# A change to a kernel

A Trainium2 kernel in Tile. Each change is traced through the code before it is run; then its result is given, and at the end why.

## The inputs

From the reference program:

~~~python
D_MODEL = 2048
BATCH = 1
SEQ = 256
DEPTH = 1
CHUNK = 64
CONV_WIDTH = 1024
CONV_K = 3
SGU_WIDTH = 1024
SGU_HEADS = 8
SGU_HEAD_DIM = SGU_WIDTH // SGU_HEADS
SGU_BLOCK = 128
N_BRANCH = 2
IN_COLS = 3 * CONV_WIDTH + 2 * SGU_WIDTH + N_BRANCH * D_MODEL
N_GROUPS = 4
EXPERTS_PER_GROUP = 4
N_EXPERTS = N_GROUPS * EXPERTS_PER_GROUP
TOP_K_INNER = 2
D_EXPERT = D_MODEL // 4
EPS = 1e-6
kernel_name = 'hybrid_shortconv_sgu_hiermoe_block'
_drawn_inputs = setup_inputs
def setup_inputs(seed: int = 0) -> dict:
    key = jax.random.key(seed)
    ks = jax.random.split(key, 20)
    f32 = jnp.float32
    nrm = lambda k, shape, scale: jax.random.normal(k, shape, f32) * scale
    L = DEPTH
    return {
        'x': jax.random.normal(ks[0], (BATCH, SEQ, D_MODEL), f32),
        'norm_mix_g': 1.0 + nrm(ks[1], (L, D_MODEL), 0.02),
        'w_in': nrm(ks[2], (L, D_MODEL, IN_COLS), D_MODEL ** -0.5),
        'conv_w': nrm(ks[3], (L, CONV_K, CONV_WIDTH), CONV_K ** -0.5),
        'sgu_ln_g': 1.0 + nrm(ks[4], (L, SGU_WIDTH), 0.02),
        'sgu_ln_b': nrm(ks[5], (L, SGU_WIDTH), 0.02),
        'sgu_w_s': nrm(ks[6], (L, SGU_HEADS, SGU_BLOCK, SGU_BLOCK), SGU_BLOCK ** -0.5),
        'sgu_b_s': 1.0 + nrm(ks[7], (L, SGU_HEADS, SGU_BLOCK), 0.02),
        'w_up_conv': nrm(ks[8], (L, CONV_WIDTH, D_MODEL), CONV_WIDTH ** -0.5),
        'w_up_sgu': nrm(ks[9], (L, SGU_WIDTH, D_MODEL), SGU_WIDTH ** -0.5),
        'w_out': nrm(ks[10], (L, D_MODEL, D_MODEL), D_MODEL ** -0.5),
        'norm_ffn_g': 1.0 + nrm(ks[11], (L, D_MODEL), 0.02),
        'w_router_group': nrm(ks[12], (L, D_MODEL, N_GROUPS), D_MODEL ** -0.5),
        'b_router_group': nrm(ks[13], (L, N_GROUPS), 0.01),
        'w_router_expert': nrm(ks[14], (L, D_MODEL, N_EXPERTS), D_MODEL ** -0.5),
        'b_router_expert': nrm(ks[15], (L, N_EXPERTS), 0.01),
        'w_exp_gate': nrm(ks[16], (L, N_EXPERTS, D_MODEL, D_EXPERT), D_MODEL ** -0.5),
        'w_exp_up': nrm(ks[17], (L, N_EXPERTS, D_MODEL, D_EXPERT), D_MODEL ** -0.5),
        'w_exp_down': nrm(ks[18], (L, N_EXPERTS, D_EXPERT, D_MODEL), D_EXPERT ** -0.5),
        'norm_final_g': 1.0 + nrm(ks[19], (D_MODEL,), 0.02),
    }
def setup_inputs(seed=0):
    import zlib
    import numpy as np
    out = dict(_drawn_inputs(seed))
    spreads = {}
    factors = {'sgu_ln_g': 8.0,
     'sgu_ln_b': 8.0,
     'sgu_b_s': 5.62,
     'norm_ffn_g': 3.001,
     'b_router_group': 8.0,
     'b_router_expert': 8.0,
     'norm_final_g': 2.91}
    for name, (base, spread) in spreads.items():
        noise = np.random.default_rng([zlib.crc32(name.encode()), seed]).standard_normal(out[name].shape)
        drawn = base * np.exp(spread * noise) if base else spread * noise
        out[name] = __import__('jax').numpy.asarray(drawn.astype(out[name].dtype))
    for name, factor in factors.items():
        out[name] = (out[name] * factor).astype(out[name].dtype)
    return out
~~~

## The kernel

This version passes the check below. Parts that the changes do not touch are left out, as marked.

~~~python
from contextlib import ExitStack
import concourse.bass as bass
import concourse.tile as tile
from concourse import mybir
from concourse._compat import with_exitstack
from concourse.masks import make_identity
F32 = mybir.dt.float32
F32R = mybir.dt.float32r
I32 = mybir.dt.int32
AF = mybir.ActivationFunctionType
ALU = mybir.AluOpType
AX = mybir.AxisListType
P = 128
D = 2048
KD = D // P
NT = 2
S = NT * P
CW = 1024
SW = 1024
HEADS = 8
NG = 4
EPG = 4
NE = NG * EPG
DE = 512
SLOT = 64
CH = 512
EPS = 1e-6
# ... lines 28 to 34 left out
):
    nc = tc.nc
    PSUM = bass.MemoryType.PSUM
    pool = ctx.enter_context(tc.tile_pool(name="sb", bufs=1))
    ps = ctx.enter_context(tc.tile_pool(name="ps", bufs=2, space=PSUM))
    def t8(shape, dt, tag, bufs, name):
        return pool.tile(shape, dt, tag=tag, bufs=bufs, name=name)
    NRAW, NHI, NLO, NX8, NY8, NM4 = 6, 3, 3, 6, 4, 7
    BUFS = {"raw": NRAW, "x8": NX8, "y8": NY8}
    def raw_tile(tag="raw"):
        return t8([P, 4, CH], F32, tag, BUFS[tag], "raw")
    def x8(shape, dt, name):
        return t8(shape, dt, "x8", NX8, name)
    def y8(shape, dt, name):
        return t8(shape, dt, "y8", NY8, name)
    def m4(shape, dt, name):
        return t8(list(shape), dt, "m4", NM4, name)
    def k2(shape, dt, name):
        return t8(list(shape), dt, "k2", 2, name)
    def k1(shape, dt, name):
        return t8(list(shape), dt, "k1", 2, name)
    def acc():
        return ps.tile([P, CH], F32, tag="acc", bufs=4, name="acc")
    def tp():
        return ps.tile([P, CH], F32, tag="tp", bufs=2, name="tp")
    def tok():
        return ps.tile([P, CH], F32, tag="tok", bufs=2, name="tok")
    def f32(ap):
        return ap.bitcast(F32)
    prm = pool.tile([80, P], F32, name="prm")
    nc.scalar.dma_start(out=prm[0:16], in_=norm_mix_g[0].rearrange("(k p) -> k p", p=P))
    nc.scalar.dma_start(out=prm[16:40], in_=conv_w[0].rearrange("r (k p) -> (r k) p", p=P))
    nc.scalar.dma_start(out=prm[40:48], in_=sgu_b_s[0])
    nc.scalar.dma_start(out=prm[48:64], in_=norm_ffn_g[0].rearrange("(k p) -> k p", p=P))
    nc.scalar.dma_start(out=prm[64:80], in_=norm_final_g.rearrange("(k p) -> k p", p=P))
    xr = x[0].rearrange("(t p) d -> t p d", p=P)
    h = [pool.tile([P, D], F32, name=f"h{t}") for t in range(NT)]
    win = w_in[0]
    VC = 3 * CW + SW
    first = [raw_tile() for _ in range(4)]
    rows = win[:, VC:VC + CH].rearrange("(q a p) c -> q p a c", q=4, p=P)
    def load_x(q):
        cs = slice(q * CH, (q + 1) * CH)
        for t in range(NT):
            nc.sync.dma_start(out=h[t][:, cs], in_=xr[t][:, cs])
    load_x(0)
    for j in range(4):
        nc.sync.dma_start(out=first[0][:, j], in_=rows[0][:, j])
    for q in range(1, 4):
        load_x(q)
        nc.sync.dma_start(out=first[q], in_=rows[q])
    ident = pool.tile([P, P], F32, name="ident")
    make_identity(nc, ident)
    fold = pool.tile([P, SLOT], F32, name="fold")
    nc.gpsimd.tensor_tensor(fold, ident[:, 0:SLOT], ident[:, SLOT:P], op=ALU.add)
    one = pool.tile([P, 1], F32, name="one")
    nc.gpsimd.memset(one, 1.0)
    ones = one.to_broadcast([P, P])
    before = pool.tile([P, P], F32R, name="before")
    beforef = k2([P, P], F32, "beforef")
    nc.gpsimd.affine_select(out=beforef, in_=ones, pattern=[[1, P]], base=0, channel_multiplier=-1,
                            compare_op=ALU.is_gt, fill=0.0)
    nc.vector.tensor_copy(before, beforef)
    oner = pool.tile([P, 1], F32R, name="oner")
    nc.vector.tensor_copy(oner, one)
    iota1 = pool.tile([P, SLOT], F32, name="iota1")
    nc.gpsimd.iota(iota1, pattern=[[1, SLOT]], base=1, channel_multiplier=0,
                   allow_small_or_imprecise_dtypes=True)
    lower = pool.tile([P, 4, 4], F32, name="lower")
    nc.gpsimd.affine_select(out=lower, in_=one.unsqueeze(2).to_broadcast([P, 4, 4]),
                            pattern=[[1, 4], [-1, 4]], base=0, channel_multiplier=0,
                            compare_op=ALU.is_gt, fill=0.0)
    mhalf = pool.tile([P, NT], F32, name="mhalf")
    nc.gpsimd.memset(mhalf, -0.5)
    warm = k1([P, NT], F32, "warm")
    nc.scalar.activation(warm, mhalf, AF.Gelu_apprx_tanh)
    pps = tp()
    nc.tensor.transpose(pps[:, 0:64], prm[0:64], ident[0:64, 0:64])
    pT = pool.tile([P, 64], F32, name="pT")
    nc.vector.tensor_copy(pT, pps[:, 0:64])
    g_mix, cw, bs, g_ffn = pT[:, 0:16], pT[:, 16:40], pT[:, 40:48], pT[:, 48:64]
    def split(rw):
        out_ = []
        for i in range(2):
            hi = t8([P, 2, CH], F32R, "hi", NHI, "whi")
            lo = t8([P, 2, CH], F32R, "lo", NLO, "wlo")
            half = rw[:, 2 * i:2 * i + 2]
            nc.scalar.activation(hi, half, AF.Copy)
            nc.vector.tensor_sub(lo, half, f32(hi))
            out_.append((hi, lo))
        return out_
    def load(src, tag="raw"):
        rw = raw_tile(tag=tag)
        nc.sync.dma_start(out=rw, in_=src)
        return rw
    def step(a, rw, lhs, i, nk):
        for n, (hi, lo) in enumerate(split(rw)):
            k0 = 4 * i + 2 * n
            for j in range(2):
                for t in range(NT):
                    lh, ll = lhs(k0 + j, t)
                    nc.tensor.matmul(a[t], lh, hi[:, j], start=(k0 + j == 0), stop=False)
                    nc.tensor.matmul(a[t], ll, hi[:, j], start=False, stop=False)
            for t in range(NT):
                for j in range(2):
                    nc.tensor.matmul(a[t], lhs(k0 + j, t)[0], lo[:, j], start=False, stop=(k0 + j == nk - 1))
    def strip(w, c0, lhs, nk):
        a = [acc() for _ in range(NT)]
        for i in range(nk // 4):
            step(a, load(w[i * CH:(i + 1) * CH, c0:c0 + CH].rearrange("(a p) c -> p a c", p=P)), lhs, i, nk)
        return a
    def of(tiles):
        def get(k, t):
            q = tiles[k // 4]
            return q[:, k % 4, 0, t * P:(t + 1) * P], q[:, k % 4, 1, t * P:(t + 1) * P]
        return get
    xT = [x8([P, 4, 2, S], F32R, f"xT{i}") for i in range(4)]
    x_of = of(xT)
    ssq1 = pool.tile([P, NT, 4], F32, name="ssq1")
    r1 = pool.tile([P, NT], F32, name="r1")
    v0 = [acc() for _ in range(NT)]
    def turn(q):
        for k in range(4 * q, 4 * q + 4):
            if k % 2 == 0:
                pt = tp() if k % 4 == 0 else tok()
            o = (k % 2) * S
            for t in range(NT):
                nc.tensor.transpose(pt[:, o + t * P:o + (t + 1) * P], h[t][:, k * P:(k + 1) * P], ident)
            hi, lo = xT[q][:, k % 4, 0, :], xT[q][:, k % 4, 1, :]
            nc.scalar.activation(hi, pt[:, o:o + S], AF.Copy, scale=g_mix[:, k:k + 1])
            nc.vector.scalar_tensor_tensor(lo, pt[:, o:o + S], g_mix[:, k:k + 1], f32(hi),
                                           op0=ALU.mult, op1=ALU.subtract)
# ... lines 167 to 177 left out
    def rsqrt_mean(dst, ssq, n):
        nc.vector.tensor_scalar(dst, ssq, 1.0 / n, EPS, op0=ALU.mult, op1=ALU.add)
        nc.gpsimd.tensor_tensor(dst, dst, mhalf[:, 0:dst.shape[1]], op=ALU.pow)
    rsqrt_mean(r1, r1, D)
    def split_to(dst, k, src):
        hi, lo = dst[k // 4][:, k % 4, 0, :], dst[k // 4][:, k % 4, 1, :]
        nc.scalar.activation(hi, src, AF.Copy)
        nc.vector.tensor_sub(lo, src, f32(hi))
    def yh_tile(name):
        return y8([P, 4, 2, S], F32R, name)
# ... lines 188 to 195 left out
        pt = tp()
# ... lines 197 to 206 left out
    mv = pool.tile([P, NT, 2], F32, name="mv")
    rv = pool.tile([P, NT], F32, name="rv")
    for t in range(NT):
        st = pool.tile([P, 2, nc.vector.BN_STATS_DIM], F32, name=f"bn{t}")
# ... lines 211 to 278 left out
    gf_bc = [m4([P, 1024], F32, f"gf{q}") for q in range(2)]
    wr = pool.tile([P, KD, NG + NE], F32, name="wr")
    rb = pool.tile([P, NG + NE], F32, name="rb")
    ssq2 = pool.tile([P, NT, 4], F32, name="ssq2")
    def gates(s):
        g = []
        for n in range(2):
            a = strip(win, gc0 + n * D + s * CH, x_of, KD)
            gt_ = m4([P, NT, CH], F32, f"gate{n}_{s}")
            for t in range(NT):
                nc.scalar.activation(gt_[:, t, :], a[t], AF.Sigmoid, scale=r1[:, t:t + 1])
            g.append(gt_)
        return g
# ... lines 292 to 308 left out
    def out_rows(s, c, mT):
        cs = slice(c * CH, (c + 1) * CH)
        a = [acc() for _ in range(NT)]
        step(a, load(w_out[0, s * CH:(s + 1) * CH, cs].rearrange("(a p) c -> p a c", p=P)), of([mT]), 0, 4)
        for t in range(NT):
            nc.vector.tensor_add(h[t][:, cs], h[t][:, cs], a[t])
    def expert_side(c):
        cs = slice(c * CH, (c + 1) * CH)
        for q in range(2):
            pt = tp()
            for n in range(2):
                k = 4 * c + 2 * q + n
                for t in range(NT):
                    nc.tensor.transpose(pt[:, n * S + t * P:n * S + (t + 1) * P], h[t][:, k * P:(k + 1) * P], ident)
            hT = m4([P, 2, S], F32, "hT")
            if q:
                nc.vector.tensor_copy(hT.rearrange("p n s -> p (n s)"), pt)
            else:
                nc.scalar.copy(hT.rearrange("p n s -> p (n s)"), pt)
            for n in range(2):
                k = 4 * c + 2 * q + n
                nc.tensor.matmul(lg_ps[0:NG + NE, 0:S], wr[:, k, :], hT[:, n], start=(k == 0), stop=(k == KD - 1))
        for t in range(NT):
            jk = k2([P, CH], F32, "jk")
            nc.scalar.activation(jk, h[t][:, cs], AF.Square, accum_out=ssq2[:, t, c:c + 1])
    NATIVE, NATIVE_OUT, AHEAD, YAT, ONV = 6, 4, 2, 24, (1, 3)
    OWN = (8, 9, 10, 11, 12, 13, 14, 15)
    tiles = []
    for g in range(NG):
        old = [("down", g - 1, j, c) for c in range(4) for j in range(EPG)] if g else []
        own = [("down", g, 2 * q + j, c) for q in range(2) for c in range(4) for j in range(2)] if g == NG - 1 else []
        for j in range(EPG):
            for i in range(4):
                tiles += [("in", g, j, i, 0), ("in", g, j, i, 1)]
                if old:
                    tiles.append(old.pop(0))
                if own and 4 * j + i in OWN:
                    tiles.append(own.pop(0))
        tiles += own
    loaded = {}
    where = ["y8"] * 2 + ["x8"] * 4 + ["y8"] * 2 + ["raw"] * 6
    ring = ["y8"] * 4 + ["raw"] * 6
    while len(where) < len(tiles):
        if len(where) == YAT:
            ring = ["raw"] * 6
        ring.append(ring.pop(0))
        where.append(ring[-1])
    def fetch(n):
        if n in loaded:
            return
        kind, g, j, c = tiles[n][:4]
        e = g * EPG + j
        if kind == "in":
            src = (w_up if tiles[n][4] else w_gate)[0, e].rearrange("(a p) c -> p a c", p=P)[:, 4 * c:4 * c + 4, :]
        else:
            src = w_down[0, e].rearrange("(a p) c -> p a c", p=P)[:, :, c * CH:(c + 1) * CH]
        end = n == len(tiles) - 1
        rw = raw_tile(where[n])
        for a in range(0, 4, 2 if end else 4):
            b = a + (2 if end else 4)
            nc.sync.dma_start(out=rw[:, a:b], in_=src[:, a:b])
        loaded[n] = rw
    gs = gates(0)
    mT = merge(0, *gs)
    for s in range(1, 4):
        gs = gates(s)
        if s == 1:
# ... lines 376 to 378 left out
            nc.scalar.dma_start(out=wr[:, :, 0:NG], in_=w_rg[0].rearrange("(k p) g -> p k g", p=P))
            nc.scalar.dma_start(out=wr[:, :, NG:], in_=w_re[0].rearrange("(k p) g -> p k g", p=P))
            nc.scalar.dma_start(out=rb[:, 0:NG], in_=b_rg[0].partition_broadcast(P))
            nc.scalar.dma_start(out=rb[:, NG:], in_=b_re[0].partition_broadcast(P))
            nc.vector.tensor_mul(wr, wr, g_ffn.unsqueeze(2).to_broadcast([P, KD, NG + NE]))
        if s < 3:
            for c in range(4):
                out_rows(s - 1, c, mT)
            mT = merge(s, *gs)
        else:
            fetch(0)
            fetch(1)
            m3 = merge(s, *gs)
            for c in range(4):
                out_rows(s - 1, c, mT)
                fetch(c + 2)
    lg_ps = tok()
    for c in range(4):
        out_rows(3, c, m3)
        fetch(6 + c)
        expert_side(c)
    sm = pool.tile
    ss = sm([P, NT], F32, name="ss")
    nc.vector.reduce_sum(ss, ssq2, axis=AX.X)
    rgt = sm([P, NT, NE, 2], F32, name="rgt")
    r2 = sm([P, NT], F32, name="r2")
    rsqrt_mean(r2, ss, D)
    lg = sm([P, NT, NG + NE], F32, name="lg")
    lgT = k1([P, S], F32, "lgT")
    nc.vector.tensor_copy(lgT[0:NG + NE], lg_ps[0:NG + NE, 0:S])
    pt = tp()
    for t in range(NT):
        nc.tensor.transpose(pt[:, t * 32:t * 32 + NG + NE], lgT[0:NG + NE, t * P:(t + 1) * P],
                            ident[0:NG + NE, 0:NG + NE])
    for t in range(NT):
        nc.vector.scalar_tensor_tensor(lg[:, t, :], pt[:, t * 32:t * 32 + NG + NE], r2[:, t:t + 1], rb,
                                       op0=ALU.mult, op1=ALU.add)
    NS = NT * (1 + NG)
    lv = lg.rearrange("p t (s e) -> p (t s) e", e=4)
# ... lines 418 to 436 left out
    nc.vector.tensor_scalar(sel, rk5[:, :, 1:, :], 2.0, None, op0=ALU.is_lt)
    msk = sm([P, NT, NG, EPG], F32R, name="msk")
    nc.vector.tensor_mul(msk, sel, ohg.unsqueeze(3).to_broadcast([P, NT, NG, EPG]))
    mk = msk.rearrange("p t g e -> p t (g e)")
    pp = tp()
    nc.tensor.matmul(pp[:, 0:2 * NE], before, mk.rearrange("p t e -> p (t e)"), start=True, stop=False)
    nc.tensor.matmul(pp[:, NE:2 * NE], oner.to_broadcast([P, P]), mk[:, 0, :], start=False, stop=True)
    slot = sm([P, NT, NE], F32, name="slot")
    nc.vector.scalar_tensor_tensor(slot, pp[:, 0:2 * NE].rearrange("p (t e) -> p t e", t=NT), 1.0, f32(mk),
                                   op0=ALU.add, op1=ALU.mult)
    def one_hot(G, g, b0, b1):
        for t in range(NT):
            ins = nc.vector.tensor_tensor(
                G[:, t, :, b0:b1], iota1.unsqueeze(1).unsqueeze(1).to_broadcast([P, EPG, b1 - b0, SLOT]),
                slot[:, t, g * EPG:(g + 1) * EPG].unsqueeze(2).unsqueeze(3).to_broadcast([P, EPG, b1 - b0, SLOT]),
                op=ALU.is_equal)
        return ins
    G = m4([P, NT, EPG, 2, SLOT], F32, "G0")
    table_ins = one_hot(G, 0, 0, 1)
    one_hot(G, 0, 1, 2)
    es = sm([P, NT, NG, EPG], F32, name="es")
    nc.vector.tensor_mul(es, ex5[:, :, 1:, :], sel)
    den = sm([P, NT, NG], F32, name="den")
    nc.vector.reduce_sum(den, es, axis=AX.X)
    zg = sm([P, NT], F32, name="zg")
    nc.vector.reduce_sum(zg, ex5[:, :, 0, :], axis=AX.X)
    nc.vector.tensor_mul(den, den, zg.unsqueeze(2).to_broadcast([P, NT, NG]))
    nc.vector.reciprocal(den, den)
    nc.vector.tensor_mul(den, den, ohg)
    rg4 = rgt.rearrange("p t (g e) w -> p t g e w", g=NG)
    for t in range(NT):
        nc.vector.tensor_mul(rg4[:, t, :, :, 1], es[:, t], den[:, t].unsqueeze(2).to_broadcast([P, NG, EPG]))
        nc.vector.tensor_copy(rgt[:, t, :, 0], r2[:, t:t + 1].to_broadcast([P, NE]))
    pp = tp()
    nc.tensor.matmul(pp[:, 0:NE], oner.to_broadcast([P, P]), mk[:, 0, :], start=True, stop=False)
    nc.tensor.matmul(pp[:, 0:NE], oner.to_broadcast([P, P]), mk[:, 1, :], start=False, stop=True)
    cnt = sm([P, 1], F32, name="cnt")
    nc.vector.reduce_max(cnt, pp[:, 0:NE], axis=AX.X)
    cnti = sm([P, 1], I32, name="cnti")
    nc.vector.tensor_copy(cnti, cnt)
    def twice(G, t, j):
        G = G if G.dtype == F32 else f32(G)
        return G[:, t, j].rearrange("p b s -> p (b s)")
    def scatter_table(G, g):
        ST = m4([P, EPG, NT, P], F32R, f"ST{g}")
        for q in range(2):
            pt = tp()
            for j in range(2):
                for t in range(NT):
                    nc.tensor.transpose(pt[:, (2 * j + t) * P:(2 * j + t + 1) * P], twice(G, t, 2 * q + j), ident)
            nc.scalar.copy(ST[:, 2 * q:2 * q + 2].rearrange("p e t c -> p (e t c)"), pt)
        pr = tp()
        for e in range(EPG):
            for t in range(NT):
                nc.tensor.matmul(pr[:, 2 * e:2 * e + 2], twice(G, t, e), rgt[:, t, g * EPG + e, :],
                                 start=(t == 0), stop=(t == NT - 1))
        rs = t8([P, EPG, 2], F32, "rs", 2, "rs")
        nc.vector.tensor_copy(rs, pr[:, 0:2 * EPG].rearrange("p (e w) -> p e w", w=2))
        return ST, rs
    def rows_tile():
        return x8([P, 4, EPG, 2, SLOT], F32R, "xg")
    def gather_first(G, xq, q, e0, ne):
        nk = CH // (ne * SLOT)
        for a in range(0, 4, nk):
            pt = tok() if (q + a // nk) % 2 else tp()
            pv = pt.rearrange("p (k e s) -> p k e s", k=nk, e=ne)
            for n in range(nk):
                k = 4 * q + a + n
                for t in range(NT):
                    nc.tensor.matmul(pv[:, n], h[t][:, k * P:(k + 1) * P], G[:, t, e0:e0 + ne, 0, :],
                                     start=(t == 0), stop=(t == NT - 1))
            for n in range(nk):
                k = 4 * q + a + n
                hi, lo = xq[:, a + n, e0:e0 + ne, 0, :], xq[:, a + n, e0:e0 + ne, 1, :]
                nc.scalar.activation(hi, pv[:, n], AF.Copy, scale=g_ffn[:, k:k + 1])
                nc.vector.scalar_tensor_tensor(lo, pv[:, n], g_ffn[:, k:k + 1], f32(hi),
                                               op0=ALU.mult, op1=ALU.subtract)
    def both_parts(c):
        for t in range(NT):
            hg = k2([P, CH], F32, "hg")
            nc.gpsimd.tensor_mul(hg, h[t][:, c * CH:(c + 1) * CH], gf_bc[c // 2][:, (c % 2) * CH:(c % 2 + 1) * CH])
            nc.scalar.activation(hgH[t][:, c * CH:(c + 1) * CH], hg, AF.Copy)
            nc.vector.tensor_sub(hgL[t][:, c * CH:(c + 1) * CH], hg, f32(hgH[t][:, c * CH:(c + 1) * CH]))
    def gather(G, xq, q):
        for a in range(4):
            k = 4 * q + a
            pt = tp()
            pv = pt.rearrange("p (b e s) -> p b e s", b=2, e=EPG)
            for b, src in enumerate((hgH, hgL)):
                for t in range(NT):
                    nc.tensor.matmul(pv[:, b], src[t][:, k * P:(k + 1) * P], G[:, t, :, 0, :],
                                     start=(t == 0), stop=(t == NT - 1))
            if a in ONV:
                nc.vector.tensor_copy(xq[:, a], pv.rearrange("p b e s -> p e b s"))
            else:
                nc.scalar.activation(xq[:, a], pv.rearrange("p b e s -> p e b s"), AF.Copy)
    def product(dst, lhs, w, k0, nk):
        for n, parts in enumerate(w):
            for i, part in enumerate(parts):
                for j in range(4 // len(w)):
                    k = k0 + 2 * n + j
                    lh = lhs(k) if len(parts) == 2 else f32(lhs(k))
                    nc.tensor.matmul(dst, lh, part[:, j, :], start=(k == 0 and i == 0),
                                     stop=(k == nk - 1 and i == len(parts) - 1))
    def of_rows(xg, j):
        return lambda k: xg[k // 4][:, k % 4, j % EPG].rearrange("p b s -> p (b s)")
    def of_hidden(hid, j):
        return lambda k: hid[:, j, k].rearrange("p b s -> p (b s)")
    def expert_hidden(pg, pu, rs, j, hid):
        gu = m4([P, 2, DE], F32, "gu")
        nc.scalar.activation(gu[:, 0, :], pg, AF.Copy, scale=rs[:, j, 0:1])
        nc.scalar.activation(gu[:, 1, :], pu, AF.Copy, scale=rs[:, j, 0:1])
        pv = [tp() for _ in range(2)]
        for n in range(2):
            nc.tensor.matmul(pv[n][0:SLOT], fold, gu[:, n, :], start=True, stop=True)
        nc.scalar.activation(gu[0:SLOT, 0, :], pv[0][0:SLOT], AF.Silu)
        nc.vector.tensor_mul(gu[0:SLOT, 1, :], gu[0:SLOT, 0, :], pv[1][0:SLOT])
        pt = tp()
        for a in range(4):
            nc.tensor.transpose(pt[:, a * SLOT:(a + 1) * SLOT], gu[0:SLOT, 1, a * P:(a + 1) * P],
                                ident[0:SLOT, 0:SLOT])
        ph = pt[:, 0:4 * SLOT].rearrange("p (a s) -> p a s", a=4)
        nc.scalar.activation(hid[:, j, :, 0, :], ph, AF.Copy)
        nc.vector.tensor_sub(hid[:, j, :, 1, :], ph, f32(hid[:, j, :, 0, :]))
    def expert_out(w, g, cnk, j, hid, ST, rs, to, first, last):
        cs = slice(cnk * CH, (cnk + 1) * CH)
        py = acc()
        product(py, of_hidden(hid, j), w, 0, 4)
        yhl = m4([P, 2, CH], F32R, "yhl")
        nc.scalar.activation(yhl[:, 0, :], py, AF.Copy, scale=rs[:, j, 1:2])
        nc.vector.scalar_tensor_tensor(yhl[:, 1, :], py, rs[:, j, 1:2], f32(yhl[:, 0, :]),
                                       op0=ALU.mult, op1=ALU.subtract)
        for b in range(2):
            for t in range(NT):
                nc.tensor.matmul(to[t], ST[:, j, t, :], yhl[:, b, :], start=(first and b == 0), stop=(last and b == 1))
        if last:
            for t in range(NT):
                nc.vector.tensor_add(h[t][:, cs], h[t][:, cs], to[t])
    ssq3 = sm([P, NT, 4], F32, name="ssq3")
    r3 = sm([P, NT], F32, name="r3")
    ov = out[0].rearrange("(t p) d -> t p d", p=P)
    def final_gain():
        gfin = x8([P, D], F32, "gfin")
        for q in range(4):
            pt = tp()
            for a in range(4):
                k = 64 + 4 * q + a
                nc.tensor.matmul(pt[:, a * P:(a + 1) * P], ident[64:80, k:k + 1].to_broadcast([16, P]), prm[64:80],
                                 start=True, stop=True)
            nc.scalar.copy(gfin[:, q * CH:(q + 1) * CH], pt)
        return gfin
    def finish(cnk, gfin):
        cs = slice(cnk * CH, (cnk + 1) * CH)
        for t in range(NT):
            jk = k2([P, CH], F32, "jk")
            nc.scalar.activation(jk, h[t][:, cs], AF.Square, accum_out=ssq3[:, t, cnk:cnk + 1])
        if cnk < 3:
            return
        nc.vector.reduce_sum(r3, ssq3, axis=AX.X)
        rsqrt_mean(r3, r3, D)
        os_ = [x8([P, D], F32, f"os{t}") for t in range(NT)]
        for q in range(4):
            qs = slice(q * CH, (q + 1) * CH)
            for t in range(NT):
                nc.vector.scalar_tensor_tensor(os_[t][:, qs], h[t][:, qs], r3[:, t:t + 1], gfin[:, qs],
                                               op0=ALU.mult, op1=ALU.mult)
                nc.sync.dma_start(out=ov[t][:, qs], in_=os_[t][:, qs])
    def beyond(e, r):
        G = k1([P, NT, SLOT], F32, "Gb")
        for t in range(NT):
            nc.vector.tensor_scalar(G[:, t], iota1, float(SLOT * r), slot[:, t, bass.ds(e, 1)],
                                    op0=ALU.add, op1=ALU.is_equal)
        pr = tp()
        for t in range(NT):
            nc.tensor.matmul(pr[0:SLOT, 0:2], G[:, t], rgt[:, t, bass.ds(e, 1), :].rearrange("p e w -> p (e w)"),
                             start=(t == 0), stop=(t == NT - 1))
        rs = t8([P, EPG, 2], F32, "rs", 2, "rsb")
        nc.vector.tensor_copy(rs[0:SLOT, 0, :], pr[0:SLOT, 0:2])
        ST = k2([P, NT, P], F32, "STb")
        pt = tp()
        for t in range(NT):
            nc.tensor.transpose(pt[0:SLOT, t * P:(t + 1) * P], G[:, t], ident)
        nc.vector.tensor_copy(ST[0:SLOT], pt[0:SLOT, 0:S].rearrange("p (t c) -> p t c", t=NT))
        xg = x8([P, KD, SLOT], F32, "xgb")
        for q in range(4):
            pt = tp()
            for j in range(4):
                ks = slice((4 * q + j) * P, (4 * q + j + 1) * P)
                for n, src in enumerate(hgH + hgL):
                    nc.tensor.matmul(pt[:, j * SLOT:(j + 1) * SLOT], f32(src[:, ks]), G[:, n % NT],
                                     start=(n == 0), stop=(n == 3))
            nc.vector.tensor_copy(xg[:, 4 * q:4 * q + 4], pt[:, 0:4 * SLOT].rearrange("p (a s) -> p a s", a=4))
        gu = m4([P, 2, DE], F32, "gub")
        for n, w in enumerate((w_gate, w_up)):
            a = acc()
            for i in range(4):
                rw = load(w[0, bass.ds(e, 1)].rearrange("o (a p) c -> p (o a) c", p=P)[:, 4 * i:4 * i + 4, :])
                for j in range(4):
                    k = 4 * i + j
                    nc.tensor.matmul(a[0:SLOT], xg[:, k], rw[:, j], start=(k == 0), stop=(k == KD - 1))
            nc.scalar.activation(gu[0:SLOT, n], a[0:SLOT], AF.Copy if n else AF.Silu, scale=rs[0:SLOT, 0, 0:1])
        nc.vector.tensor_mul(gu[0:SLOT, 0], gu[0:SLOT, 0], gu[0:SLOT, 1])
        pt = tp()
        for a in range(4):
            nc.tensor.transpose(pt[:, a * SLOT:(a + 1) * SLOT], gu[0:SLOT, 0, a * P:(a + 1) * P], ident[0:SLOT, 0:SLOT])
        hid = k1([P, 4, SLOT], F32, "hidb")
        nc.vector.tensor_copy(hid, pt[:, 0:4 * SLOT].rearrange("p (a s) -> p a s", a=4))
        for q in range(4):
            cs = slice(q * CH, (q + 1) * CH)
            rw = load(w_down[0, bass.ds(e, 1)].rearrange("o (a p) c -> p (o a) c", p=P)[:, :, cs])
            py = acc()
            for a in range(4):
                nc.tensor.matmul(py[0:SLOT], hid[:, a], rw[:, a], start=(a == 0), stop=(a == 3))
            yb = m4([P, CH], F32, "yb")
            nc.scalar.activation(yb[0:SLOT], py[0:SLOT], AF.Copy, scale=rs[0:SLOT, 0, 1:2])
            for t in range(NT):
                to = tok()
                nc.tensor.matmul(to, ST[0:SLOT, t], yb[0:SLOT], start=True, stop=True)
                nc.vector.tensor_add(h[t][:, cs], h[t][:, cs], to)
    xg, G0 = [], G
    ready = {}
    def prepare(n):
        fetch(n)
        kind, g, j, c = tiles[n][:4]
        if kind == "in":
            native = (c * 2 + tiles[n][4] + 8 * j) % NATIVE == NATIVE - 1
        else:
            native = g == NG - 1 and n % NATIVE_OUT == 0
        rw = loaded.pop(n)
        if native:
            ready[n] = [(rw,)]
        elif n in (1, 2):
            with tc.issue_after(exp_ins.ins), tc.issue_after(table_ins.ins):
                ready[n] = split(rw)
        else:
            ready[n] = split(rw)
    hids, sts, tos = {}, {}, {}
    upto = 0
    for n, tile_ in enumerate(tiles):
        while upto < min(n + 1 + AHEAD, len(tiles)):
            prepare(upto)
            upto += 1
        w = ready.pop(n)
        kind, g, j, c = tile_[:4]
        last = g == NG - 1
        if kind == "in":
            if (j, c, tile_[4]) == (0, 0, 0):
                if g:
                    xg, xn = xn, []
                else:
                    xn = []
                hids[g] = x8([P, EPG, 4, 2, SLOT], F32R, f"hid{g}")
            if (j, tile_[4]) == (0, 0):
                if g == 0:
                    for q in range(len(xg), min(c + 2, 4)):
                        xg.append(rows_tile())
                        gather_first(G, xg[q], q, 0, 2)
                if c == 3:
                    sts[g] = scatter_table(G, g)
                    if not last:
                        G = m4([P, NT, EPG, 2, SLOT], F32R, f"G{g + 1}")
                        one_hot(G, g + 1, 0, 2)
            if (c, tile_[4]) == (0, 0):
                pgu = acc(), acc()
            product(pgu[tile_[4]], of_rows(xg, j), w, 4 * c, KD)
            if tile_[4]:
                if (g, j) == (0, 0):
                    gather_first(G0, xg[c], c, 2, 2)
                if (g, j) == (0, 2):
                    if c == 0:
                        hgH = [y8([P, D], F32R, f"hgH{t}") for t in range(NT)]
                        hgL = [y8([P, D], F32R, f"hgL{t}") for t in range(NT)]
                    both_parts(c)
                if j == EPG - 1 and not last:
                    xn.append(rows_tile())
                    gather(G, xn[c], c)
                if c == 3:
                    expert_hidden(*pgu, sts[g][1], j, hids[g])
        elif not last:
            if j == 0:
                tos[g] = [tok() for _ in range(NT)]
            expert_out(w, g, c, j, hids[g], *sts[g], tos[g], j == 0, j == EPG - 1)
        else:
            if (j, c) == (2, 0):
                gfin = final_gain()
            if j % 2 == 0:
                tos[g] = [tok() if j else tp() for _ in range(NT)]
            expert_out(w, g, c, j, hids[g], *sts[g], tos[g], j % 2 == 0, j % 2 == 1)
            if j == EPG - 1:
                finish(c, gfin)
    most = nc.values_load(cnti[0:1, 0:1], min_val=0, max_val=S)
    with tc.If(most > SLOT):
        with tc.For_i(0, NE, 1) as e:
            for r in range(1, S // SLOT):
                beyond(e, r)
        for cnk in range(4):
            finish(cnk, gfin)
_INS = ['x', 'norm_mix_g', 'w_in', 'conv_w', 'sgu_ln_g', 'sgu_ln_b', 'sgu_w_s', 'sgu_b_s',
        'w_up_conv', 'w_up_sgu', 'w_out', 'norm_ffn_g', 'w_router_group', 'b_router_group',
        'w_router_expert', 'b_router_expert', 'w_exp_gate', 'w_exp_up', 'w_exp_down', 'norm_final_g']
_OUTS = [((1, 256, 2048), 'float32')]
def kernel(**inputs):
    import numpy as _np
    import concourse.bacc as _bacc
    import concourse.tile as _tile
    from concourse import mybir as _mybir
    from concourse.bass_utils import run_bass_kernel_spmd as _run
    nc = _bacc.Bacc("TRN2", target_bir_lowering=False, num_devices=1)
    arrays, args = {}, []
    for name in _INS:
        a = _np.ascontiguousarray(inputs[name])
        arrays[f"in_{name}_dram"] = a
        args.append(nc.dram_tensor(f"in_{name}_dram", a.shape, _mybir.dt.from_np(a.dtype), kind="ExternalInput").ap())
    for i, (shape, dtype) in enumerate(_OUTS):
        dt = _mybir.dt.from_np(_np.dtype(dtype))
        args.append(nc.dram_tensor(f"out_{i}_dram", shape, dt, kind="ExternalOutput").ap())
# ... lines 753 to 758 left out
~~~

## The check

Each version is built for the chip and then run in the instruction-level simulator with its race detector on. The run must end, and the outputs must be finite and agree with the reference within bounds. A version can fail by a data race, a semaphore race, a deadlock, NaN or inf, wrong values, a read of memory that it has not written, or a refusal by the build. The simulator fills memory that was never written with NaN and refuses most reads of bytes that still belong to an earlier tile. Tile gives a tile its slot at its first write; tiles of one tag take their slots in the order in which the code first writes them, while other ready work may be reordered; a deadlock over slots is found when the kernel is built.

## Change 1, to the kernel above

~~~diff
--- before.py
+++ after.py
@@ -61,12 +61,11 @@
         return ps.tile([P, CH], F32, tag="tok", bufs=2, name="tok")
     def f32(ap):
         return ap.bitcast(F32)
-    prm = pool.tile([80, P], F32, name="prm")
+    prm = pool.tile([64, P], F32, name="prm")
     nc.scalar.dma_start(out=prm[0:16], in_=norm_mix_g[0].rearrange("(k p) -> k p", p=P))
     nc.scalar.dma_start(out=prm[16:40], in_=conv_w[0].rearrange("r (k p) -> (r k) p", p=P))
     nc.scalar.dma_start(out=prm[40:48], in_=sgu_b_s[0])
     nc.scalar.dma_start(out=prm[48:64], in_=norm_ffn_g[0].rearrange("(k p) -> k p", p=P))
-    nc.scalar.dma_start(out=prm[64:80], in_=norm_final_g.rearrange("(k p) -> k p", p=P))
     xr = x[0].rearrange("(t p) d -> t p d", p=P)
     h = [pool.tile([P, D], F32, name=f"h{t}") for t in range(NT)]
     win = w_in[0]
@@ -109,7 +108,7 @@
     warm = k1([P, NT], F32, "warm")
     nc.scalar.activation(warm, mhalf, AF.Gelu_apprx_tanh)
     pps = tp()
-    nc.tensor.transpose(pps[:, 0:64], prm[0:64], ident[0:64, 0:64])
+    nc.tensor.transpose(pps[:, 0:64], prm, ident[0:64, 0:64])
     pT = pool.tile([P, 64], F32, name="pT")
     nc.vector.tensor_copy(pT, pps[:, 0:64])
     g_mix, cw, bs, g_ffn = pT[:, 0:16], pT[:, 16:40], pT[:, 40:48], pT[:, 48:64]
@@ -331,7 +330,15 @@
         for t in range(NT):
             jk = k2([P, CH], F32, "jk")
             nc.scalar.activation(jk, h[t][:, cs], AF.Square, accum_out=ssq2[:, t, c:c + 1])
-    NATIVE, NATIVE_OUT, AHEAD, YAT, ONV = 6, 4, 2, 24, (1, 3)
+        return hT
+    def both_parts(c):
+        for t in range(NT):
+            hg = k2([P, CH], F32, "hg")
+            nc.gpsimd.tensor_mul(hg, h[t][:, c * CH:(c + 1) * CH], gf_bc[c // 2][:, (c % 2) * CH:(c % 2 + 1) * CH])
+            nc.scalar.activation(hgH[t][:, c * CH:(c + 1) * CH], hg, AF.Copy)
+            nc.vector.tensor_sub(hgL[t][:, c * CH:(c + 1) * CH], hg, f32(hgH[t][:, c * CH:(c + 1) * CH]))
+    NATIVE, NATIVE_OUT, AHEAD, WARM, ONV = 6, 3, 2, 26, (1, 3)
+    GAT, XAT = 2, 26
     OWN = (8, 9, 10, 11, 12, 13, 14, 15)
     tiles = []
     for g in range(NG):
@@ -346,10 +353,10 @@
                     tiles.append(own.pop(0))
         tiles += own
     loaded = {}
-    where = ["y8"] * 2 + ["x8"] * 4 + ["y8"] * 2 + ["raw"] * 6
-    ring = ["y8"] * 4 + ["raw"] * 6
+    where = ["y8"] * 4 + ["x8"] + ["raw"] * 6 + ["x8"]
+    ring = ["raw"] * 6 + ["x8"]
     while len(where) < len(tiles):
-        if len(where) == YAT:
+        if len(where) == XAT:
             ring = ["raw"] * 6
         ring.append(ring.pop(0))
         where.append(ring[-1])
@@ -393,10 +400,14 @@
                 out_rows(s - 1, c, mT)
                 fetch(c + 2)
     lg_ps = tok()
+    hgH = [x8([P, D], F32R, f"hgH{t}") for t in range(NT)]
+    hgL = [x8([P, D], F32R, f"hgL{t}") for t in range(NT)]
     for c in range(4):
         out_rows(3, c, m3)
         fetch(6 + c)
-        expert_side(c)
+        hT = expert_side(c)
+        if c < 3:
+            both_parts(c)
     sm = pool.tile
     ss = sm([P, NT], F32, name="ss")
     nc.vector.reduce_sum(ss, ssq2, axis=AX.X)
@@ -451,7 +462,7 @@
                 slot[:, t, g * EPG:(g + 1) * EPG].unsqueeze(2).unsqueeze(3).to_broadcast([P, EPG, b1 - b0, SLOT]),
                 op=ALU.is_equal)
         return ins
-    G = m4([P, NT, EPG, 2, SLOT], F32, "G0")
+    G = m4([P, NT, EPG, 2, SLOT], F32R, "G0")
     table_ins = one_hot(G, 0, 0, 1)
     one_hot(G, 0, 1, 2)
     es = sm([P, NT, NG, EPG], F32, name="es")
@@ -474,9 +485,12 @@
     nc.vector.reduce_max(cnt, pp[:, 0:NE], axis=AX.X)
     cnti = sm([P, 1], I32, name="cnti")
     nc.vector.tensor_copy(cnti, cnt)
+    both_parts(3)
+    idle = acc()
+    for _ in range(WARM):
+        nc.tensor.matmul(idle[:, 0:P], ident, hT[:, 0, 0:P], start=True, stop=True)
     def twice(G, t, j):
-        G = G if G.dtype == F32 else f32(G)
-        return G[:, t, j].rearrange("p b s -> p (b s)")
+        return f32(G[:, t, j].rearrange("p b s -> p (b s)"))
     def scatter_table(G, g):
         ST = m4([P, EPG, NT, P], F32R, f"ST{g}")
         for q in range(2):
@@ -494,33 +508,11 @@
         nc.vector.tensor_copy(rs, pr[:, 0:2 * EPG].rearrange("p (e w) -> p e w", w=2))
         return ST, rs
     def rows_tile():
-        return x8([P, 4, EPG, 2, SLOT], F32R, "xg")
-    def gather_first(G, xq, q, e0, ne):
-        nk = CH // (ne * SLOT)
-        for a in range(0, 4, nk):
-            pt = tok() if (q + a // nk) % 2 else tp()
-            pv = pt.rearrange("p (k e s) -> p k e s", k=nk, e=ne)
-            for n in range(nk):
-                k = 4 * q + a + n
-                for t in range(NT):
-                    nc.tensor.matmul(pv[:, n], h[t][:, k * P:(k + 1) * P], G[:, t, e0:e0 + ne, 0, :],
-                                     start=(t == 0), stop=(t == NT - 1))
-            for n in range(nk):
-                k = 4 * q + a + n
-                hi, lo = xq[:, a + n, e0:e0 + ne, 0, :], xq[:, a + n, e0:e0 + ne, 1, :]
-                nc.scalar.activation(hi, pv[:, n], AF.Copy, scale=g_ffn[:, k:k + 1])
-                nc.vector.scalar_tensor_tensor(lo, pv[:, n], g_ffn[:, k:k + 1], f32(hi),
-                                               op0=ALU.mult, op1=ALU.subtract)
-    def both_parts(c):
-        for t in range(NT):
-            hg = k2([P, CH], F32, "hg")
-            nc.gpsimd.tensor_mul(hg, h[t][:, c * CH:(c + 1) * CH], gf_bc[c // 2][:, (c % 2) * CH:(c % 2 + 1) * CH])
-            nc.scalar.activation(hgH[t][:, c * CH:(c + 1) * CH], hg, AF.Copy)
-            nc.vector.tensor_sub(hgL[t][:, c * CH:(c + 1) * CH], hg, f32(hgH[t][:, c * CH:(c + 1) * CH]))
-    def gather(G, xq, q):
+        return y8([P, 4, EPG, 2, SLOT], F32R, "xg")
+    def gather(G, xq, q, first=False):
         for a in range(4):
             k = 4 * q + a
-            pt = tp()
+            pt = tok() if first and a % 2 else tp()
             pv = pt.rearrange("p (b e s) -> p b e s", b=2, e=EPG)
             for b, src in enumerate((hgH, hgL)):
                 for t in range(NT):
@@ -542,16 +534,16 @@
         return lambda k: xg[k // 4][:, k % 4, j % EPG].rearrange("p b s -> p (b s)")
     def of_hidden(hid, j):
         return lambda k: hid[:, j, k].rearrange("p b s -> p (b s)")
-    def expert_hidden(pg, pu, rs, j, hid):
+    def expert_hidden(pg, pu, rs, j, hid, bank):
         gu = m4([P, 2, DE], F32, "gu")
         nc.scalar.activation(gu[:, 0, :], pg, AF.Copy, scale=rs[:, j, 0:1])
         nc.scalar.activation(gu[:, 1, :], pu, AF.Copy, scale=rs[:, j, 0:1])
-        pv = [tp() for _ in range(2)]
+        pv = [bank() for _ in range(2)]
         for n in range(2):
             nc.tensor.matmul(pv[n][0:SLOT], fold, gu[:, n, :], start=True, stop=True)
         nc.scalar.activation(gu[0:SLOT, 0, :], pv[0][0:SLOT], AF.Silu)
         nc.vector.tensor_mul(gu[0:SLOT, 1, :], gu[0:SLOT, 0, :], pv[1][0:SLOT])
-        pt = tp()
+        pt = bank()
         for a in range(4):
             nc.tensor.transpose(pt[:, a * SLOT:(a + 1) * SLOT], gu[0:SLOT, 1, a * P:(a + 1) * P],
                                 ident[0:SLOT, 0:SLOT])
@@ -576,30 +568,31 @@
     r3 = sm([P, NT], F32, name="r3")
     ov = out[0].rearrange("(t p) d -> t p d", p=P)
     def final_gain():
-        gfin = x8([P, D], F32, "gfin")
-        for q in range(4):
-            pt = tp()
-            for a in range(4):
-                k = 64 + 4 * q + a
-                nc.tensor.matmul(pt[:, a * P:(a + 1) * P], ident[64:80, k:k + 1].to_broadcast([16, P]), prm[64:80],
-                                 start=True, stop=True)
-            nc.scalar.copy(gfin[:, q * CH:(q + 1) * CH], pt)
+        gfin = y8([P, D], F32, "gfin")
+        nc.sync.dma_start(out=gfin, in_=norm_final_g.partition_broadcast(P))
         return gfin
-    def finish(cnk, gfin):
-        cs = slice(cnk * CH, (cnk + 1) * CH)
+    def squares(cnk):
         for t in range(NT):
             jk = k2([P, CH], F32, "jk")
-            nc.scalar.activation(jk, h[t][:, cs], AF.Square, accum_out=ssq3[:, t, cnk:cnk + 1])
-        if cnk < 3:
-            return
+            nc.scalar.activation(jk, h[t][:, cnk * CH:(cnk + 1) * CH], AF.Square, accum_out=ssq3[:, t, cnk:cnk + 1])
+    def final_norm(gfin):
+        os_ = [y8([P, D], F32, f"os{t}") for t in range(NT)]
+        for q in range(3):
+            qs = slice(q * CH, (q + 1) * CH)
+            for t in range(NT):
+                nc.gpsimd.tensor_mul(os_[t][:, qs], h[t][:, qs], gfin[:, qs])
         nc.vector.reduce_sum(r3, ssq3, axis=AX.X)
         rsqrt_mean(r3, r3, D)
-        os_ = [x8([P, D], F32, f"os{t}") for t in range(NT)]
         for q in range(4):
             qs = slice(q * CH, (q + 1) * CH)
             for t in range(NT):
-                nc.vector.scalar_tensor_tensor(os_[t][:, qs], h[t][:, qs], r3[:, t:t + 1], gfin[:, qs],
-                                               op0=ALU.mult, op1=ALU.mult)
+                if q == 3:
+                    nc.vector.scalar_tensor_tensor(os_[t][:, qs], h[t][:, qs], r3[:, t:t + 1], gfin[:, qs],
+                                                   op0=ALU.mult, op1=ALU.mult)
+                elif t:
+                    nc.scalar.activation(os_[t][:, qs], os_[t][:, qs], AF.Copy, scale=r3[:, t:t + 1])
+                else:
+                    nc.vector.tensor_scalar(os_[t][:, qs], os_[t][:, qs], r3[:, t:t + 1], None, op0=ALU.mult)
                 nc.sync.dma_start(out=ov[t][:, qs], in_=os_[t][:, qs])
     def beyond(e, r):
         G = k1([P, NT, SLOT], F32, "Gb")
@@ -617,7 +610,7 @@
         for t in range(NT):
             nc.tensor.transpose(pt[0:SLOT, t * P:(t + 1) * P], G[:, t], ident)
         nc.vector.tensor_copy(ST[0:SLOT], pt[0:SLOT, 0:S].rearrange("p (t c) -> p t c", t=NT))
-        xg = x8([P, KD, SLOT], F32, "xgb")
+        xg = y8([P, KD, SLOT], F32, "xgb")
         for q in range(4):
             pt = tp()
             for j in range(4):
@@ -653,15 +646,15 @@
                 to = tok()
                 nc.tensor.matmul(to, ST[0:SLOT, t], yb[0:SLOT], start=True, stop=True)
                 nc.vector.tensor_add(h[t][:, cs], h[t][:, cs], to)
-    xg, G0 = [], G
+    xg = []
     ready = {}
     def prepare(n):
         fetch(n)
         kind, g, j, c = tiles[n][:4]
         if kind == "in":
-            native = (c * 2 + tiles[n][4] + 8 * j) % NATIVE == NATIVE - 1
+            native = n >= 16 and (c * 2 + tiles[n][4] + 8 * j) % NATIVE == NATIVE - 1
         else:
-            native = g == NG - 1 and n % NATIVE_OUT == 0
+            native = g == NG - 1 and (len(tiles) - 1 - n) % NATIVE_OUT == 0
         rw = loaded.pop(n)
         if native:
             ready[n] = [(rw,)]
@@ -679,6 +672,8 @@
         w = ready.pop(n)
         kind, g, j, c = tile_[:4]
         last = g == NG - 1
+        if n == len(tiles) - GAT:
+            gfin = final_gain()
         if kind == "in":
             if (j, c, tile_[4]) == (0, 0, 0):
                 if g:
@@ -690,7 +685,7 @@
                 if g == 0:
                     for q in range(len(xg), min(c + 2, 4)):
                         xg.append(rows_tile())
-                        gather_first(G, xg[q], q, 0, 2)
+                        gather(G, xg[q], q, True)
                 if c == 3:
                     sts[g] = scatter_table(G, g)
                     if not last:
@@ -700,37 +695,30 @@
                 pgu = acc(), acc()
             product(pgu[tile_[4]], of_rows(xg, j), w, 4 * c, KD)
             if tile_[4]:
-                if (g, j) == (0, 0):
-                    gather_first(G0, xg[c], c, 2, 2)
-                if (g, j) == (0, 2):
-                    if c == 0:
-                        hgH = [y8([P, D], F32R, f"hgH{t}") for t in range(NT)]
-                        hgL = [y8([P, D], F32R, f"hgL{t}") for t in range(NT)]
-                    both_parts(c)
                 if j == EPG - 1 and not last:
                     xn.append(rows_tile())
                     gather(G, xn[c], c)
                 if c == 3:
-                    expert_hidden(*pgu, sts[g][1], j, hids[g])
+                    expert_hidden(*pgu, sts[g][1], j, hids[g], acc if last and j > 1 else tp)
         elif not last:
             if j == 0:
                 tos[g] = [tok() for _ in range(NT)]
             expert_out(w, g, c, j, hids[g], *sts[g], tos[g], j == 0, j == EPG - 1)
         else:
-            if (j, c) == (2, 0):
-                gfin = final_gain()
             if j % 2 == 0:
                 tos[g] = [tok() if j else tp() for _ in range(NT)]
             expert_out(w, g, c, j, hids[g], *sts[g], tos[g], j % 2 == 0, j % 2 == 1)
             if j == EPG - 1:
-                finish(c, gfin)
+                squares(c)
+    final_norm(gfin)
     most = nc.values_load(cnti[0:1, 0:1], min_val=0, max_val=S)
     with tc.If(most > SLOT):
         with tc.For_i(0, NE, 1) as e:
             for r in range(1, S // SLOT):
                 beyond(e, r)
         for cnk in range(4):
-            finish(cnk, gfin)
+            squares(cnk)
+        final_norm(gfin)
 _INS = ['x', 'norm_mix_g', 'w_in', 'conv_w', 'sgu_ln_g', 'sgu_ln_b', 'sgu_w_s', 'sgu_b_s',
         'w_up_conv', 'w_up_sgu', 'w_out', 'norm_ffn_g', 'w_router_group', 'b_router_group',
         'w_router_expert', 'b_router_expert', 'w_exp_gate', 'w_exp_up', 'w_exp_down', 'norm_final_g']
~~~

### Trace

1. The diff, hunk by hunk.
 - `prm` goes from [80, P] to [64, P]. The `norm_final_g` rows and their DMA go, and the transpose takes `prm` whole.
 - `expert_side` returns `hT` (tag m4). `both_parts` moves up. `YAT` goes, `WARM`, `GAT`, `XAT` come, `NATIVE_OUT` is 3.
 - `where` becomes four y8, x8, six raw, x8, then a ring of six raw and one x8 until index 26, then raw.
 - `hgH`, `hgL` move from y8 to x8 and are filled beside `expert_side`. G0 becomes F32R.
 - `both_parts(3)` and 26 idle matmuls into an `acc` bank are added. `twice` bitcasts after the slice.
 - `xg` and `xgb` move from x8 to y8. `gather_first` goes and `gather` alternates tok and tp at first.
 - `expert_hidden` takes its banks from `acc` for j = 2, 3 of the last group.
 - `gfin` is a broadcast DMA in y8. `finish` becomes `squares` and `final_norm`, with `os_` in y8.
 - `native` is changed for n < 16 and for the last downs.

2. `prm`. Rows 0:16, 16:40, 40:48 and 48:64 are all written by the remaining four DMAs, so the 64-row transpose reads no unwritten row. The only reader of rows 64:80 was the old `final_gain`, whose matmul is deleted. Closed.

3. Which x8 tiles exist, in first-write order? The printed ones are `xT0..3`, tile 4, then the four of `both_parts(0)` (hgH0, hgL0, hgH1, hgL1), hid0, the ring tiles, and hid1 to hid3. By hand, indices 12 to 17 are raw, 18 is x8, 19 to 24 raw, 25 x8, and from 26 raw. So the x8 weight tiles are 4, 11, 18 and 25. `merge` is left out, so the tag of `mT` and `m3` is not shown. Taking the tight case, both in x8: xT4 + mT + m3 = 6. `gates(3)` is the last printed user of `x_of`, so xT releases four slots. Tile 4 and three hg tiles take those, and the fourth hg tile takes the slot of mT, last read by `out_rows(2, 3, mT)`, earlier in the code. With m3 that is exactly 6, and no release needed depends on a later write.

4. x8 afterwards. The hg tiles live to the end because `beyond` reads them. Two slots remain. hid0 is first written at n = 7 and takes m3's slot. Tile 11 is fetched by `prepare(11)` at n = 9 and takes tile 4's slot, released by its split. Tiles 18 and 25 follow in that slot: 18 % 6 = 0 and 25 % 6 = 1, so neither is native and each releases at its split. hid1 (n in group 1, j = 0, c = 3) takes tile 25's slot. hid2 needs hid0, whose last read is the last old down of group 1, before group 2 begins. hid3 needs hid1 likewise. Two hids live at once, 4 + 2 = 6. Closed.

5. y8 has four slots: tiles 0 to 3, then xg0 to xg3. Does xg1 wait on something that waits for xg1? At n = 0, `prepare` has run splits 0, 1, 2 in code order, with `hi` limited to 3 slots. Halves number 0a, 0b, 1a fit; 1b needs 0a released, by `product` at n = 0. xg1 takes tile 1's slot, so it needs 1b, so it needs `product(0)`, which the code writes after `gather(xg[1])`. That product reads only xg0, the hi and lo parts and an acc bank. xg0 needs tile 0, which splits 0a and 0b release. The xg1 gather can fill both tp and both tok banks and wait, but `product` uses `acc`, and ready work may be issued ahead of the waiting evacuation. The chain is 0a read, 1b written, tile 1 free, xg1 written: no cycle.

6. The next y8 slots. xg2 (n = 2) needs tile 2, whose second half waits for 1a, read by the product at n = 1 with xg0. xg3 (n = 4) needs tile 3, whose second half waits for 2a, read at n = 2 with xg1. Both precede. For later groups `xn.append(rows_tile())` at j = 3 comes after the product of the same c with `xg[c]`, the last read of that tile, so each new row tile finds its slot: n = 24, 25 for xg0 of group 0. Closed.

7. y8 at the tail. There are 3·48 + 48 = 192 tiles, so `gfin` is made at n = 190, when all group 3 "in" tiles are past. gfin + os0 + os1 is 3 of 4 slots. In the conditional, `xgb` is the fourth or reuses a freed one, and the new `os_` pair reuses the output tiles once their DMAs end.

8. raw: tiles 5 to 9 are fetched among `out_rows(3, c)` loads. Before tile 9 the holders are tiles 5 to 8 and the load of c = 3, so tile 9 makes 6. The load is released by its split. No block.

9. Contents of hgH and hgL. `both_parts(c)` follows `out_rows(3, c, m3)`, which adds the last of four contributions to columns c. h is next written by the downs of group 0, which are in group 1. `both_parts(3)` precedes the first gather. `gf_bc` is filled in left-out lines (376 to 378 are not shown), but the older code also read it without a printed write after them. All four column parts of every hg tile are written before a gather with k in 12..15.

10. G0 in F32R: `one_hot` writes `G[:, t, :, b0:b1]` for both b, and `gather` pairs F32R hg with F32R G. `twice` returns an equal-size F32 bitcast, and `rgt` is F32, so those matmuls stay fp32 on both sides. hi and lo copies of one-hot sums keep the split, and g_ffn is already in `gf_bc`.

11. Idle matmuls: `ident` and `hT` are F32, both in SBUF, [P, P] by [P, P], with start and stop set; the output is 128 of 512 columns of one bank. The Trainium skill's PSUM page says TensorE writes land in issue order, and no other tile shares the bank. hT was fully written by the copy at c = 3, q = 1. It holds one of seven m4 slots beside gf1 and G0, and none of its readers waits for a later m4 tile.

12. Banks for the last group. `tos[3]` for j = 0 holds both tp. `expert_hidden` at j = 2 now takes three acc tiles: pv0 and pv1 with pgu fill four, and `pt` takes a pgu slot, evacuated into `gu` first. The later py and pgu follow. No cycle.

13. The tail arithmetic. For q < 3, GpSimd forms h·gfin in SBUF (the Trainium skill's GPSIMD page bars it only from PSUM), then ACT or DVE scales by r3 in place; q = 3 is done in one DVE operation. Each slice is written before its store. `squares(c)` follows the final add for c, at j = 3. gfin's broadcast source is the D-long vector, so [P, D] matches. In the conditional, both run again after h changes.

14. `native` tiles keep `[(rw,)]`, for which `product` takes four k from one part with an F32 left operand. n = 191 is native: (191 − 191) % 3 = 0; its two half DMAs cover all four rows.

15. Nothing found fails. The riskiest access is the first write of xg1 into tile 1's y8 slot, closed by `product(pgu[tile_[4]], of_rows(xg, j), w, 4 * c, KD)` reading only xg0 at n = 0, with the x8 fill of exactly six next. What remains open is the left-out `merge`. The forecast is a pass.

Verdict before the run: it passes the check (chance of passing: 85 in 100).

### Result

The version passed the check.

## Why change 1 passed

A near version deadlocked:

~~~text
DeadlockException: Deadlock detected!
Tile gub_9191 (needed by I-9093, BassTileLoopBlock from kernel.py::730) is waiting for a slot of tag 'm4' of pool 'sb' (bufs=7); only 2 of that tag's slots are held (by gfin0_7906, gfin1_7907), but this control-flow block can't start until as many are free as its body uses.
If the tiles on a line above must be live at the same time, raise bufs= for their tag or give some of them another tag.
  line 754, in kernel: with _tile.TileContext(nc) as tc:
~~~

From that version to this one (the hunks that bear on the fault; 14 others are left out):

~~~diff
--- before.py
+++ after.py
@@ -395,8 +401,12 @@
                 fetch(c + 2)
     lg_ps = tok()
+    hgH = [x8([P, D], F32R, f"hgH{t}") for t in range(NT)]
+    hgL = [x8([P, D], F32R, f"hgL{t}") for t in range(NT)]
     for c in range(4):
         out_rows(3, c, m3)
         fetch(6 + c)
-        expert_side(c)
+        hT = expert_side(c)
+        if c < 3:
+            both_parts(c)
     sm = pool.tile
     ss = sm([P, NT], F32, name="ss")
@@ -578,28 +569,29 @@
     ov = out[0].rearrange("(t p) d -> t p d", p=P)
     def final_gain():
-        gfin = [m4([P, 2, CH], F32, f"gfin{q}") for q in range(2)]
-        for q in range(4):
-            pt = tp()
-            for a in range(4):
-                k = 64 + 4 * q + a
-                nc.tensor.matmul(pt[:, a * P:(a + 1) * P], ident[64:80, k:k + 1].to_broadcast([16, P]), prm[64:80],
-                                 start=True, stop=True)
-            nc.scalar.copy(gfin[q // 2][:, q % 2], pt)
+        gfin = y8([P, D], F32, "gfin")
+        nc.sync.dma_start(out=gfin, in_=norm_final_g.partition_broadcast(P))
         return gfin
-    def finish(cnk, gfin):
-        cs = slice(cnk * CH, (cnk + 1) * CH)
+    def squares(cnk):
         for t in range(NT):
             jk = k2([P, CH], F32, "jk")
-            nc.scalar.activation(jk, h[t][:, cs], AF.Square, accum_out=ssq3[:, t, cnk:cnk + 1])
-        if cnk < 3:
-            return
+            nc.scalar.activation(jk, h[t][:, cnk * CH:(cnk + 1) * CH], AF.Square, accum_out=ssq3[:, t, cnk:cnk + 1])
+    def final_norm(gfin):
+        os_ = [y8([P, D], F32, f"os{t}") for t in range(NT)]
+        for q in range(3):
+            qs = slice(q * CH, (q + 1) * CH)
+            for t in range(NT):
+                nc.gpsimd.tensor_mul(os_[t][:, qs], h[t][:, qs], gfin[:, qs])
         nc.vector.reduce_sum(r3, ssq3, axis=AX.X)
         rsqrt_mean(r3, r3, D)
-        os_ = [x8([P, D], F32, f"os{t}") for t in range(NT)]
         for q in range(4):
             qs = slice(q * CH, (q + 1) * CH)
             for t in range(NT):
-                nc.vector.scalar_tensor_tensor(os_[t][:, qs], h[t][:, qs], r3[:, t:t + 1], gfin[q // 2][:, q % 2],
-                                               op0=ALU.mult, op1=ALU.mult)
+                if q == 3:
+                    nc.vector.scalar_tensor_tensor(os_[t][:, qs], h[t][:, qs], r3[:, t:t + 1], gfin[:, qs],
+                                                   op0=ALU.mult, op1=ALU.mult)
+                elif t:
+                    nc.scalar.activation(os_[t][:, qs], os_[t][:, qs], AF.Copy, scale=r3[:, t:t + 1])
+                else:
+                    nc.vector.tensor_scalar(os_[t][:, qs], os_[t][:, qs], r3[:, t:t + 1], None, op0=ALU.mult)
                 nc.sync.dma_start(out=ov[t][:, qs], in_=os_[t][:, qs])
     def beyond(e, r):
@@ -619,5 +611,5 @@
             nc.tensor.transpose(pt[0:SLOT, t * P:(t + 1) * P], G[:, t], ident)
         nc.vector.tensor_copy(ST[0:SLOT], pt[0:SLOT, 0:S].rearrange("p (t c) -> p t c", t=NT))
-        xg = x8([P, KD, SLOT], F32, "xgb")
+        xg = y8([P, KD, SLOT], F32, "xgb")
         for q in range(4):
             pt = tp()
~~~

The place most easily broken is the conditional loop, `with tc.For_i(0, NE, 1) as e:`. The deciding rule comes from the message: the control-flow block "can't start until as many are free as its body uses".

In the near version `final_gain` made `gfin = [m4([P, 2, CH], F32, f"gfin{q}") for q in range(2)]`. The gain is read again by the last `finish` inside the conditional, after the loop, so both tiles stay held across it. Tag m4 has 7 slots, which leaves 5. The unrolled body requests one `gub` and four `yb` per `r`, for r = 1, 2, 3: 15 m4 tiles in all. How the builder turns 15 requests into a need is not printed; likely the whole ring of 7.

The passing line is `gfin = y8([P, D], F32, "gfin")`, so gfin holds no m4 slot there. In y8 it holds one of 4 slots across the loop, and the three `xgb` requests fit the other 3 once the first `os_` pair is stored.

`xgb` moves from x8 to y8 too; `hgH` and `hgL` hold 4 of 6 x8 slots through the loop, leaving 2. A version with `xgb` left in x8 was not run. The kernel before the change kept gfin in x8, where 5 of 6 slots stayed free for the three `xgb` tiles.

On a chip. No chip run of this version is shown, and a pass in the simulator leaves that open.

The trace in hindsight. The forecast was right. One detail is false: step 8 puts the fetch of tile 5 among the `out_rows(3, c)` loads, but `fetch(c + 2)` at s = 3, c = 3 fetches it after `out_rows(2, 3, mT)`, before that loop; the count of 6 raw tiles there is unchanged. The recounts hold: 192 tiles (32 + 48 + 48 + 64 by group), x8 weight tiles at 4, 11, 18 and 25, 4 + 2 = 6 x8 slots.

Steps 3 to 6 settle the straight-line slot order. Step 7 came nearest the real risk, with gfin in y8 and "`xgb` is the fourth or reuses a freed one", but it did not count the slots that must be free before the loop can start, and no step counted m4 there. The run settles that the loop starts.

Step 3 assumed a tight case for the left-out `merge`, and step 9 rested on the unprinted fill of `gf_bc`; the pass shows that neither fails in the simulator, but it does not show which tag `merge` uses.

To carry over. When a change gives a new tag to a tile that is read after a Tile loop but not inside it, subtract the slots it holds across the loop from that tag's `bufs` and compare the rest with the tiles the loop body requests under that tag.
